# A change to a kernel

A Trainium2 kernel in Tile for eight cores. Each change is traced through the code before it is run; then its result is given, and at the end why.

## The inputs

From the reference program:

~~~python
D_MODEL = 1024
BATCH = 1
SEQ = 256
DEPTH = 2
GRID_W = 64
CTX_LEN = 256
HEAD_DIM = 64
AXIS_DIM = HEAD_DIM // 2
ROPE_THETA = 10000.0
A_HEADS = 6
A_KV = 2
A_GROUP = A_HEADS // A_KV
C_HEADS = 6
C_KV = 2
C_GROUP = C_HEADS // C_KV
POOL_GROUPS = 4
POOL_CH = 64
POOL_WIDTH = POOL_GROUPS * POOL_CH
POOL_WINDOWS = (2, 4, 8, 16)
WINDOW = 128
Q_BLOCK = 128
BAND = Q_BLOCK + 2 * WINDOW
D_FF = 4 * D_MODEL
N_BRANCH = 3
A_QW = A_HEADS * HEAD_DIM
A_KVW = A_KV * HEAD_DIM
C_QW = C_HEADS * HEAD_DIM
C_KVW = C_KV * HEAD_DIM
IN_SPLITS = (A_QW, A_KVW, A_KVW, C_QW, C_KVW, C_KVW, POOL_WIDTH, D_MODEL, D_MODEL, D_MODEL)
IN_WIDTH = A_QW + 2 * A_KVW + C_QW + 2 * C_KVW + POOL_WIDTH + N_BRANCH * D_MODEL
EPS = 1e-6
NEG = -1e30
kernel_name = "hybrid_prefix_gqa_pool_window_block"
_drawn_inputs = setup_float32
def setup_float32(seed: int = 0) -> dict:
    key = jax.random.key(0)
    ks = jax.random.split(key, 24)
    f32 = jnp.float32
    nrm = lambda k, shp, s: jax.random.normal(k, shp, f32) * s
    return {
        "x": nrm(ks[0], (BATCH, SEQ, D_MODEL), 1.0),
        "c": nrm(ks[1], (BATCH, D_MODEL), 1.0),
        "ctx": nrm(ks[2], (BATCH, CTX_LEN, D_MODEL), 1.0),
        "c_ctx": nrm(ks[3], (D_MODEL,), 1.0),
        "w_ada": nrm(ks[4], (DEPTH, D_MODEL, 6 * D_MODEL), 0.5 * D_MODEL ** -0.5),
        "b_ada": nrm(ks[5], (DEPTH, 6 * D_MODEL), 0.02),
        "norm1": 1.0 + nrm(ks[6], (DEPTH, D_MODEL), 0.1),
        "norm2": 1.0 + nrm(ks[7], (DEPTH, D_MODEL), 0.1),
        "w_in": nrm(ks[8], (DEPTH, D_MODEL, IN_WIDTH), D_MODEL ** -0.5),
        "q_norm_a": 1.0 + nrm(ks[9], (DEPTH, HEAD_DIM), 0.1),
        "k_norm_a": 1.0 + nrm(ks[10], (DEPTH, HEAD_DIM), 0.1),
        "q_norm_c": 1.0 + nrm(ks[11], (DEPTH, HEAD_DIM), 0.1),
        "k_norm_c": 1.0 + nrm(ks[12], (DEPTH, HEAD_DIM), 0.1),
        "sink_c": nrm(ks[13], (DEPTH, C_HEADS), 0.5),
        "w_pool": nrm(ks[14], (DEPTH, POOL_GROUPS, POOL_CH, POOL_CH), POOL_CH ** -0.5),
        "pool_scale": 1.0 + nrm(ks[15], (DEPTH, POOL_WIDTH), 0.1),
        "w_br_a": nrm(ks[16], (DEPTH, A_QW, D_MODEL), A_QW ** -0.5),
        "w_br_b": nrm(ks[17], (DEPTH, POOL_WIDTH, D_MODEL), POOL_WIDTH ** -0.5),
        "w_br_c": nrm(ks[18], (DEPTH, C_QW, D_MODEL), C_QW ** -0.5),
        "w_out": nrm(ks[19], (DEPTH, D_MODEL, D_MODEL), D_MODEL ** -0.5),
        "w_mlp1": nrm(ks[20], (DEPTH, D_MODEL, D_FF), D_MODEL ** -0.5),
        "w_mlp2": nrm(ks[21], (DEPTH, D_FF, D_MODEL), D_FF ** -0.5),
    }
def setup_float32(seed=0):
    import zlib
    import numpy as np
    out = dict(_drawn_inputs(seed))
    spreads = {}
    factors = {'ctx': 3.212,
     'q_norm_a': 8.0,
     'k_norm_a': 8.0,
     'q_norm_c': 8.0,
     'k_norm_c': 8.0,
     'sink_c': 8.0,
     'pool_scale': 2.729}
    for name, (base, spread) in spreads.items():
        noise = np.random.default_rng([zlib.crc32(name.encode()), seed]).standard_normal(out[name].shape)
        drawn = base * np.exp(spread * noise) if base else spread * noise
        out[name] = __import__('jax').numpy.asarray(drawn.astype(out[name].dtype))
    for name, factor in factors.items():
        out[name] = (out[name] * factor).astype(out[name].dtype)
    return out
def setup_inputs():
    return {k: jnp.asarray(v).astype(jnp.bfloat16) for k, v in setup_float32(0).items()}
~~~

## The kernel

This version passes the check below. Parts that the changes do not touch are left out, as marked.

~~~python
import numpy as np
import ml_dtypes
import concourse.bass as bass
from concourse import mybir
A = mybir.ActivationFunctionType
O = mybir.AluOpType
BF = mybir.dt.bfloat16
F32 = mybir.dt.float32
I32 = mybir.dt.int32
AX = mybir.AxisListType.X
ALL = ("core_a", "core_b", "hbm")
EPS = 1e-6
GROUPS = [list(range(8))]
_END = object()
BLK = 128
SINGLE = ("z5", "gtmp", "dgr", "ropeb", "f", "P", "dg", "sqj", "qs", "ks", "kl", "mt", "rsb")
KAPPA = 5.01747
K1 = -3.11107
K0 = 4.35114
def input_shard_spec():
    return {
        "w_br_a": (None, None, ALL),
        "w_br_b": (None, None, ALL),
        "w_br_c": (None, None, ALL),
        "w_out": (None, None, ALL),
        "w_mlp1": (None, None, ALL),
        "w_mlp2": (None, ALL, None),
    }
NF = 128 + 128 + 8 + 8
NB = 128 + 256
def _tables():
# ... lines 32 to 39 left out
    for pid in range(8):
# ... lines 41 to 52 left out
        if is_c:
            ok = (k <= q) if half == 0 else (q <= k)
            tb[pid, :, 0:128] = np.where(ok, 0.0, -1e30)
        w = (2, 4, 8, 16)[grp]
        P = np.zeros((256, 256), np.float64)
# ... lines 58 to 63 left out
            tb[pid, :, 128 + j * 128:256 + j * 128] = Pm[b * BLK:(b + 1) * BLK]
    return tf, tb.astype(ml_dtypes.bfloat16)
def kernel(tc, ins, outs):
    with tc.sbuf_pool(name="sb", bufs=1) as sb, tc.sbuf_pool(name="wk", bufs=2) as wk, \
            tc.psum_pool(name="ps", bufs=7) as ps:
        _Kernel(tc, ins, outs, sb, wk, ps).run()
class _Kernel:
    def __init__(self, tc, ins, outs, sb, wk, ps):
        self.tc, self.nc, self.ins, self.outs = tc, tc.nc, ins, outs
        self.sb, self.wk, self.ps = sb, wk, ps
        self.n = 0
        self.loads = []
    def t(self, shape, dt, name):
        self.n += 1
        return self.sb.tile(shape, dt, name=f"{name}_{self.n}", tag=f"{name}_{self.n}")
    def w(self, shape, dt, tag):
        self.n += 1
        if tag in SINGLE or tag[:-1] in SINGLE:
            return self.sb.tile(shape, dt, name=f"{tag}_{self.n}", tag=tag)
        return self.wk.tile(shape, dt, name=f"{tag}_{self.n}", tag=tag)
    def p(self, cols=512, dt=F32):
        self.n += 1
        return self.ps.tile([128, cols], dt, name=f"ps_{self.n}", tag="b")
    def load(self, out, in_, window=2):
        i = self.nc.sync.dma_start(out=out, in_=in_)
        if len(self.loads) >= window:
            self.tc.add_manual_dep(
                i.ins, self.loads[-window].ins.name,
                mybir.DependencyInfo(mybir.DependencyClass.Sync, mybir.DependencyReason.DATA),
                reason="bounded load queue")
        self.loads.append(i)
        return i
    def rsqrt_steps(self, V, shape, tag):
        v = self.nc.vector
        y0 = self.w(shape, F32, tag + "y")
        a = self.w(shape, F32, tag + "a")
        w = self.w(shape, F32, tag + "w")
        q = self.w(shape, F32, tag + "q")
        y = self.w(shape, F32, tag + "r")
        v.tensor_scalar(y0[:].bitcast(I32), V.bitcast(I32), -0.5, float(0x5F300000), O.mult, O.add)
        yield
        v.tensor_tensor(a[:], y0[:], y0[:], O.mult)
        yield
        v.tensor_tensor(w[:], a[:], V, O.mult)
        yield
        v.scalar_tensor_tensor(q[:], w[:], K1, w[:], O.add, O.mult)
        yield
        v.scalar_tensor_tensor(y[:], q[:], K0, y0[:], O.add, O.mult)
        return y
    def rsqrt(self, V, shape, tag):
        g = self.rsqrt_steps(V, shape, tag)
        while True:
            try:
                next(g)
            except StopIteration as e:
                return e.value
    def load_first(self):
        nc, ins = self.nc, self.ins
        tf, tb = _tables()
        tfd, tbd = nc.inline_tensor(tf, name="tabf"), nc.inline_tensor(tb, name="tabb")
        idd = nc.inline_tensor(np.eye(128).astype(ml_dtypes.bfloat16), name="ident")
        self.xin = []
        for s in range(2):
            self.xin.append(self.sb.tile([128, 2, 1024], BF, name="xin%d" % s, tag="xh%d" % s))
        q = nc.scalar
        self.crow = self.t([16, 128], BF, "crow")
        q.dma_start(out=self.crow[0:8, :], in_=ins["c"][:, :].rearrange("o (k p) -> (o k) p", p=128))
        q.dma_start(out=self.crow[8:16, :], in_=ins["c_ctx"][:].rearrange("(k p) -> k p", p=128))
        self.id = self.t([128, 128], BF, "id")
        q.dma_start(out=self.id[:], in_=idd[:, :])
        self.idb = self.id[:]
        z = self.t([128, 1], F32, "actw")
        nc.scalar.activation(z[:], self.ones32[:, 0:1], A.Tanh)
        xv = ins["x"][0].rearrange("(b p) f -> p b f", p=128)
        for b in range(2):
            self.load(self.xin[0][:, b], xv[:, b], 8)
        pid = nc.sync.partition_id()
        self.pid = pid
        self.wadaA = self.t([128, 8, 256], BF, "wadaA")
        wa = ins["w_ada"][:, :, :].rearrange("l (k p) n -> l p k n", p=128)
        self.load(self.wadaA[:], wa[0][:, :, bass.ds(pid * 256, 256)], 8)
        self.rows = self.t([128, 128], BF, "rows")
        q = nc.gpsimd
        q.dma_start(out=self.rows[0:96, :], in_=ins["b_ada"][:, :].rearrange("l (c p) -> (l c) p", p=128))
        q.dma_start(out=self.rows[96:112, :], in_=ins["norm1"][:, :].rearrange("l (c p) -> (l c) p", p=128))
        q.dma_start(out=self.rows[112:128, :], in_=ins["norm2"][:, :].rearrange("l (c p) -> (l c) p", p=128))
        self.tf = self.t([128, NF], F32, "tf")
        self.load(self.tf[:], tfd[bass.ds(pid, 1)].rearrange("o p n -> p (o n)"), 8)
        self.W = [dict(), dict()]
        self.gn = self.t([128, 4, 2, 64], BF, "gn")
        for j, nm in enumerate(("q_norm_a", "q_norm_c", "k_norm_a", "k_norm_c")):
            q.dma_start(out=self.gn[:, j], in_=ins[nm][:, :].unsqueeze(0).to_broadcast([128, 2, 64]))
        self.load_wq(0, 8)
        self.load(self.xin[1][:], ins["ctx"][0].rearrange("(b p) f -> p b f", p=128), 8)
        self.tb = self.t([128, NB], BF, "tb")
        self.load(self.tb[:], tbd[bass.ds(pid, 1)].rearrange("o p n -> p (o n)"), 8)
        self.load_wg(0, 8)
        self.load_small()
    def load_wq(self, l, window=1):
        ins, pid, W = self.ins, self.pid, self.W[l]
        wi = ins["w_in"][l].rearrange("(k p) n -> p k n", p=128)
        br, kv, grp = pid // 4, (pid // 2) % 2, pid // 2
        wq = W["q"] = self.t([128, 8, 384], BF, "wq")
        self.load(wq[:, :, 192:256], wi[:, :, bass.ds(br * 640 + kv * 64 + 384, 64)], window)
        self.load(wq[:, :, 256:320], wi[:, :, bass.ds(br * 640 + kv * 64 + 512, 64)], window)
        i = self.load(wq[:, :, 0:192], wi[:, :, bass.ds(br * 640 + kv * 192, 192)], window)
        if l == 0:
            self.after_ada = i
        self.load(wq[:, :, 320:384], wi[:, :, bass.ds(grp * 64 + 1280, 64)], window)
    def load_wg(self, l, window=1):
        ins, pid, W = self.ins, self.pid, self.W[l]
        wi = ins["w_in"][l].rearrange("(k p) n -> p k n", p=128)
        wg = W["g"] = self.t([128, 3, 8, 128], BF, "wg")
        for j, b in enumerate((0, 2, 1)):
            self.load(wg[:, j], wi[:, :, bass.ds(pid * 128 + 1536 + 1024 * b, 128)], window)
    def load_small(self):
        nc, ins = self.nc, self.ins
        pid = self.pid
        kv, grp = (pid // 2) % 2, pid // 2
        self.sink = self.t([128, 2, 3], BF, "sink")
        self.psc = self.t([128, 2], BF, "psc")
        self.wpool = self.t([64, 2, 64], BF, "wpool")
        with nc.allow_non_contiguous_dma("small"):
            self.load(self.sink[:], ins["sink_c"][:, bass.ds(kv * 3, 3)].unsqueeze(0).to_broadcast([128, 2, 3]), 8)
            for l in range(2):
                self.load(self.wpool[:, l, :], ins["w_pool"][l, bass.ds(grp, 1)].rearrange("o c d -> (o c) d"), 8)
                self.load(self.psc[64:128, l:l + 1], ins["pool_scale"][l, bass.ds(grp * 64, 64)].unsqueeze(1), 8)
        self.xown = []
        for nm in ("x", "ctx"):
            xo = self.t([128, 2, 128], BF, "xo")
            self.load(xo[:], ins[nm][0].rearrange("(b p) f -> p b f", p=128)[:, :, bass.ds(pid * 128, 128)], 8)
            self.xown.append(xo)
    def load_br(self, l, window=1):
        ins, W = self.ins, self.W[l]
        w01 = W["b01"] = self.t([128, 2, 2, 128], BF, "wb01")
        w2 = W["b2"] = self.t([128, 4, 128], BF, "wb2")
        for br, nm in enumerate(("w_br_a", "w_br_c")):
            v = ins[nm][l].rearrange("(kv r) n -> r kv n", r=192)
            self.load(w01[:, br], v[0:128], window)
            self.load(w2[0:64, br * 2:br * 2 + 2], v[128:192], window)
        wb = W["bb"] = self.t([128, 4, 128], BF, "wbb")
        self.load(wb[64:128], ins["w_br_b"][l].rearrange("(g r) n -> r g n", r=64), window)
        wo = W["o"] = self.t([128, 8, 128], BF, "wo")
        self.load(wo[:], ins["w_out"][l].rearrange("(k p) n -> p k n", p=128), window)
    def load_ada(self, l, window):
        wa = self.ins["w_ada"][:, :, :].rearrange("l (k p) n -> l p k n", p=128)
        if l == 0:
            self.wadaB = self.sb.tile([128, 8, 1280], BF, name="wadaB", tag="big")
        c0, c1, base, n = ((0, 512, 2048, 512), (512, 1280, 0, 768))[l]
        for h in range(2):
            self.load(self.wadaB[:, h * 4:h * 4 + 4, c0:c1],
                      wa[l][:, h * 4:h * 4 + 4, bass.ds(self.pid * n + base, n)], window)
    def load_mlp(self, l, window=1):
        ins, W = self.ins, self.W[l]
        if l == 0:
            w1 = self.t([128, 8, 512], BF, "w1")
            w2 = self.t([128, 4, 1024], BF, "w2")
        else:
            big = self.sb.tile([128, 8192], BF, name="wmlp1", tag="big")
            w1 = big[:, 0:4096].rearrange("p (k n) -> p k n", k=8)
            w2 = big[:, 4096:8192].rearrange("p (k n) -> p k n", k=4)
        W["1"], W["2"] = w1, w2
        v = ins["w_mlp1"][l].rearrange("(k p) n -> p k n", p=128)
        for h in range(2):
            self.load(w1[:, h * 4:h * 4 + 4], v[:, h * 4:h * 4 + 4], window)
        v = ins["w_mlp2"][l].rearrange("(k p) n -> p k n", p=128)
        for h in range(2):
            self.load(w2[:, h * 2:h * 2 + 2], v[:, h * 2:h * 2 + 2], window)
    def gather(self, dst, src, pat="R p f -> S p R f", rearrange=None):
        cc = self.cc
        sem = cc.sems[self.sem_i]
        self.sem_i += 1
        if rearrange:
            inc = cc.remote_dma_broadcast_einops(dst, src, remote_sem=sem, rearrange=rearrange)
        else:
            inc = cc.remote_dma_broadcast_einops(dst, src, remote_sem=sem, repeat=pat)
        cc.wait_inc(sem, inc, acquire=[dst])
    def ada_cond(self):
        nc = self.nc
        V, S, T = nc.vector, nc.scalar, nc.tensor
        pt = self.p(1024, BF)
        T.transpose(pt[:, 0:16], self.crow[:], self.idb[0:16, 0:16])
        th = self.t([128, 16], F32, "th")
        S.activation(th[:], pt[:, 0:16], A.Tanh, scale=0.5)
        cs = self.t([128, 16], F32, "cs")
        V.scalar_tensor_tensor(cs[:], th[:], 1.0, pt[:, 0:16], O.add, O.mult)
        self.cT = self.t([128, 16], BF, "cT")
        V.tensor_scalar(self.cT[:], cs[:], 0.5, None, O.mult)
    def ada_setup(self):
        V, T = self.nc.vector, self.nc.tensor
# ... lines 254 to 258 left out
        mA = self.t([128, 4], F32, "mA")
        ma = self.nc.scalar.activation(mA[:], pa[:, 0:4], A.Copy)
        self.tc.add_manual_dep(
            self.after_ada.ins, ma.ins.name,
            mybir.DependencyInfo(mybir.DependencyClass.Sync, mybir.DependencyReason.DATA), reason="exchange first")
        self.gather(self.eA[:], mA[:])
    def ada_vec(self):
        V, T = self.nc.vector, self.nc.tensor
        pr = self.p(1024, BF)
        T.transpose(pr[:, 0:128], self.rows[:], self.idb)
        self.vec = self.t([128, 128], F32, "vec")
        V.tensor_copy(self.vec[:], pr[:, 0:128])
    def ada_rest(self, l):
        S, T = self.nc.scalar, self.nc.tensor
        j0, j1 = ((0, 4), (4, 10))[l]
        pb = self.p()
        for j in range(j0, j1):
            for k in range(8):
                T.matmul(pb[:, 2 * j:2 * j + 2], lhsT=self.wadaB[:, k, j * 128:(j + 1) * 128],
                         rhs=self.cT[:, k::8], start=(k == 0), stop=(k == 7))
        mB = self.t([128, 2 * (j1 - j0)], F32, "mB")
        S.activation(mB[:], pb[:, 2 * j0:2 * j1], A.Copy)
        self.gather(self.eB[l][:], mB[:])
    def ada_own(self):
        V = self.nc.vector
        self.ada = [self.t([128, 96], F32, "ada") for _ in range(2)]
        tmp = self.t([128, 4, 8], F32, "nwtmp")
        self.nw = self.t([128, 4], F32, "nw")
        V.tensor_tensor(tmp[:], self.vec[:, 96:128].rearrange("p (i r) -> p i r", r=8),
                        self.tf[:, 264:272].unsqueeze(1).to_broadcast([128, 4, 8]), O.mult)
        V.reduce_sum(self.nw[:], tmp[:], axis=AX)
        self.g1h, self.gsc2, self.g2, self.gsc1, self.shb = {}, {}, {}, {}, {}
    def ada_vectors(self, l):
        V = self.nc.vector
        n, k0 = ((4, 16), (6, 0))[l]
        e = self.eB[l][:].rearrange("p r (j v) -> p r j v", v=2)
        b = self.vec[:, l * 48 + k0:l * 48 + 48].rearrange("p (r j) -> p r j", r=8).unsqueeze(3)
        V.tensor_tensor(self.ada[l][:, 2 * k0:96].rearrange("p (r j v) -> p r j v", r=8, v=2), e,
                        b.to_broadcast([128, 8, n, 2]), O.add)
        o = self.t([128, 12], F32, "own")
        tmp = self.t([128, 12, 8], F32, "owntmp")
        i0 = k0 // 8
        src = self.ada[l][:].rearrange("p (i r v) -> p i v r", i=6, r=8)
        oh = self.tf[:, 264:272].unsqueeze(1).unsqueeze(1).to_broadcast([128, 6 - i0, 2, 8])
        tv = tmp[:].rearrange("p (i v) r -> p i v r", i=6)[:, i0:]
        V.tensor_tensor(tv, src[:, i0:], oh, O.mult)
        V.reduce_sum(o[:, 2 * i0:12], tmp[:, 2 * i0:12, :], axis=AX)
        nw = self.nw
        g1h = self.g1h[l] = self.t([128, 2], F32, "g1h")
        V.tensor_scalar(g1h[:], o[:, 4:6], 0.5, None, O.mult)
        gs = self.gsc2[l] = self.t([128, 2], F32, "gs2")
        V.tensor_scalar(gs[:], o[:, 8:10], 1.0, nw[:, 2 + l:3 + l], O.add, O.mult)
        self.g2[l] = o[:, 10:12]
        keys = [("sh2_%d" % l, 3)]
        if l == 1:
            gs = self.gsc1[1] = self.t([128, 2], F32, "gs1")
            V.tensor_scalar(gs[:], o[:, 2:4], 1.0, nw[:, 1:2], O.add, O.mult)
            keys.append(("sh1_1", 0))
        for key, i in keys:
            sb = self.shb[key] = self.t([128, 16], BF, "shb")
            V.tensor_copy(sb[:], self.ada[l][:, i * 16:(i + 1) * 16])
    def head_tables(self, l):
        V = self.nc.gpsimd
# ... lines 322 to 342 left out
    def head_tables2(self):
        V = self.nc.vector
# ... lines 345 to 354 left out
    def h0_norm(self, s):
        V, S, T = self.nc.vector, self.nc.scalar, self.nc.tensor
# ... lines 357 to 363 left out
        rs = self.rsqrt(v[:], [128, 2], "r0")
# ... lines 365 to 378 left out
    def own_res(self, s):
        T, S = self.nc.tensor, self.nc.scalar
        po = self.p(1024, BF)
        for b in range(2):
            T.transpose(po[:, b * 128:(b + 1) * 128], self.xown[s][:, b], self.idb)
        xo = self.t([128, 256], F32, "res")
        S.activation(xo[:], po[:, 0:256], A.Copy)
        self.res[s] = xo
    def ada0(self):
        V = self.nc.vector
        a = self.t([128, 16, 2], F32, "ada0")
        V.tensor_tensor(a[:].rearrange("p (r j) v -> p r j v", r=8),
                        self.eA[:].rearrange("p r (j v) -> p r j v", v=2),
                        self.vec[:, 0:16].rearrange("p (r j) -> p r j", r=8).unsqueeze(3).to_broadcast([128, 8, 2, 2]),
                        O.add)
        g = self.t([128, 8, 2], F32, "gsc0")
        V.scalar_tensor_tensor(g[:], a[:, 8:16], 1.0, self.vec[:, 96:104].unsqueeze(2).to_broadcast([128, 8, 2]),
                               O.add, O.mult)
        self.a0, self.g0 = a, g
    def h0_mod(self, s, h):
        V, S = self.nc.vector, self.nc.scalar
        for k in (0, 3, 1, 4, 2, 5, 6, 7):
            src = self.xnT[s][k]
            if k > 2:
                V.tensor_scalar(h[:, k], src, self.g0[:, k, s:s + 1], self.a0[:, k, s:s + 1], O.mult, O.add)
                yield
            else:
                S.activation(h[:, k], src, A.Identity, scale=self.g0[:, k, s:s + 1], bias=self.a0[:, k, s:s + 1])
    def bias_rows(self, l, s, c0, c1):
        S, T = self.nc.scalar, self.nc.tensor
        sh = self.shb["sh1_%d" % l]
        pb = self.p()
        for k in range(8):
            col = s * 1 + 2 * k
            T.matmul(pb[:, 0:c1 - c0], lhsT=sh[:, col:col + 1].to_broadcast([128, 128]),
                     rhs=self.W[l]["q"][:, k, c0:c1], start=(k == 0), stop=(k == 7))
        b = self.t([128, c1 - c0], F32, "brow")
        S.activation(b[:], pb[:, 0:c1 - c0], A.Copy)
        return b
    def proj(self, l, h, kv_only=False):
        T = self.nc.tensor
        W = self.W[l]["q"]
        za, zb = self.p(), self.p()
        if kv_only:
            for b, z in ((0, za), (1, zb)):
                for k in range(8):
                    T.matmul(z[:, 0:128], lhsT=h[:, k, b * 128:(b + 1) * 128], rhs=W[:, k, 192:320],
                             start=(k == 0), stop=(k == 7))
        else:
            for k in range(8):
                T.matmul(za[:, 0:384], lhsT=h[:, k, bass.ds(self.off_m, 128)], rhs=W[:, k, :],
                         start=(k == 0), stop=(k == 7))
            for k in range(8):
                T.matmul(zb[:, 0:192], lhsT=h[:, k, bass.ds(self.off_o, 128)], rhs=W[:, k, 192:384],
                         start=(k == 0), stop=(k == 7))
        return za, zb
    def heads(self, l, s, za, zb, out, rs=None, brow=None, kv_only=False):
        nc = self.nc
        V, S, T = nc.vector, nc.scalar, nc.tensor
        c = "xc"[s]
        n0 = 3 if kv_only else 0
        nu = 64 if kv_only else 128
        vu = self.t([128, 2, 128], BF, "vu")
        out["vu"] = vu
        z5 = self.w([128, 5, 64], F32, "z5" + c)
        if rs is None:
            S.activation(z5[:, 0:4].rearrange("p h d -> p (h d)"), za[:, 0:256], A.Copy)
            S.activation(z5[:, 4], zb[:, 0:64], A.Copy)
            zm, zk1 = z5[:, 0:4].rearrange("p h d -> p (h d)"), z5[:, 4]
        else:
            a = 192 if kv_only else 256
            r0 = 0 if kv_only else 2
            b0 = 0 if kv_only else 192
            w = 64 if kv_only else 256
            V.scalar_tensor_tensor(z5[:, n0:4].rearrange("p h d -> p (h d)"), za[:, 0:w], rs[:, r0:r0 + 1],
                                   brow[:, 0:w] if not kv_only else brow[:, 0:64], O.mult, O.add)
            V.scalar_tensor_tensor(z5[:, 4], zb[:, 0:64], rs[:, r0 + 1:r0 + 2], brow[:, b0:b0 + 64], O.mult, O.add)
            zm, zk1 = z5[:, 0:4].rearrange("p h d -> p (h d)"), z5[:, 4]
        if kv_only and rs is not None:
            zm = z5[:, 0:4].rearrange("p h d -> p (h d)")
        slots = [zm[:, j * 64:(j + 1) * 64] for j in range(4)] + [zk1]
        ss = self.w([128, 5], F32, "ssq" + c)
        jk = self.w([128, 5, 64], BF, "sqj" + c)
        for j in range(n0, 5):
            if rs is not None and j in (1, 4):
                V.scalar_tensor_tensor(jk[:, j], slots[j], 1.0, slots[j], O.mult, O.mult, accum_out=ss[:, j:j + 1])
            else:
                S.activation(jk[:, j], slots[j], A.Square, accum_out=ss[:, j:j + 1])
        f = self.w([128, 5, 64], F32, "f" + c)
        yield "z"
        if s == 1:
            z4 = z5[:]
            if n0 == 0:
                V.tensor_tensor(f[:, 0:3], z5[:, 0:3], self.g5[l][:, 0:1].to_broadcast([128, 3, 64]), O.mult)
                yield
            V.tensor_tensor(f[:, 3:5], z5[:, 3:5], self.g5[l][:, 1:2].to_broadcast([128, 2, 64]), O.mult)
            yield
        else:
            tb = self.w([128, 5, 64], F32, "ropeb")
            V.tensor_tensor(f[:], z5[:], self.ts[l][:], O.mult)
            yield
            for e in range(2):
                V.tensor_tensor(tb[:, :, e::2], z5[:, :, 1 - e::2], self.tx[l][:, :, e::2], O.mult)
                yield
            V.tensor_tensor(f[:], f[:], tb[:], O.add)
        yield "f"
        v = self.w([128, 5], F32, "vq" + c)
        V.tensor_scalar(v[:, n0:5], ss[:, n0:5], KAPPA / 64, KAPPA * EPS, O.mult, O.add)
        yield
        if not kv_only:
            qs = self.w([128, 3, 2, 64], BF, "qs" + c)
            V.tensor_copy(qs[:, :, 0], f[:, 0:3])
            yield
        rq = yield from self.rsqrt_steps(v[:, n0:5], [128, 5 - n0], "rq%d%s" % (n0, c))
        if not kv_only:
            V.tensor_tensor(qs[:, :, 1], f[:, 0:3], qs[:, :, 0], O.subtract)
        yield
        ks = self.w([128, 2, 2, 64], BF, "ks" + c)
        kl = self.w([128, 2, 2, 64], BF, "kl" + c)
        k0 = 3 - n0
        for b in range(2):
            S.activation(ks[:, b], f[:, 3 + b:4 + b].to_broadcast([128, 2, 64]), A.Copy, scale=rq[:, k0 + b:k0 + b + 1])
            yield
        for b in range(2):
# ... lines 503 to 509 left out
        for b in range(2):
            T.transpose(pt[:, 384 + b * 128:512 + b * 128], ks[:, b].rearrange("p a d -> p (a d)"), self.idb)
        if not kv_only:
            pq = self.p(1024, BF)
            qT = self.t([128, 3, 128], BF, "qT")
            for h in range(3):
                T.transpose(pq[:, h * 128:(h + 1) * 128], qs[:, h].rearrange("p a d -> p (a d)"), self.idb)
            out["qT"] = qT
        for b in range(2):
            T.transpose(pt[:, 640 + b * 128:768 + b * 128], kl[:, b].rearrange("p a d -> p (a d)"), self.idb)
        if not kv_only:
            S.activation(qT[:].rearrange("p h t -> p (h t)"), pq[:, 0:384], A.Copy)
        V.tensor_copy(kT[:].rearrange("p h t -> p (h t)"), pt[:, 384:640])
        V.tensor_copy(klT[:].rearrange("p h t -> p (h t)"), pt[:, 640:896])
        out["kT"], out["klT"] = kT, klT
        yield "T"
        if not kv_only:
            sc = self.w([128, 2, 3], F32, "qsc" + c)
            V.tensor_scalar(sc[:, 0], rq[:, 0:3], 0.125, None, O.mult)
            V.tensor_scalar(sc[:, 1], rq[:, 0:3], -0.125, None, O.mult)
            out["sc"] = sc
        for b, z in ((0, za), (1, zb)):
            o0 = (256 if b == 0 else 64) if not kv_only else 64
            if rs is None:
                S.activation(vu[:, b, 0:nu], z[:, o0:o0 + nu], A.Copy)
            else:
                r0 = 0 if kv_only else 2
                bo = 64 if kv_only else 256
                V.scalar_tensor_tensor(vu[:, b, 0:nu], z[:, o0:o0 + nu], rs[:, r0 + b:r0 + b + 1],
                                       brow[:, bo:bo + nu], O.mult, O.add)
        yield "v"
    def gate_steps(self, l, h, pg):
        T = self.nc.tensor
        W = self.W[l]["g"]
        for j in range(3):
            if j % 2 == 0:
                pg.append(self.p())
            d = pg[j // 2][:, (j % 2) * 256:(j % 2 + 1) * 256]
            for k in range(8):
                T.matmul(d, lhsT=W[:, j, k, :], rhs=h[:, k, 0:256], start=(k == 0), stop=(k == 7))
            yield
    def gate_mm(self, l, h):
        pg = []
        self.step(self.gate_steps(l, h, pg), 9)
        return pg
    def gate_act(self, pg, g):
        S = self.nc.scalar
        S.activation(g[:, 0:2], pg[0][:].rearrange("p (j t) -> p j t", j=2), A.Tanh, scale=0.5)
        S.activation(g[:, 2], pg[1][:, 0:256], A.Tanh, scale=0.5)
    def gate_bias(self, l, s):
        T, V = self.nc.tensor, self.nc.vector
        W = self.W[l]["g"]
        sh = self.shb["sh1_%d" % l]
        pb = self.p()
        for j in range(3):
            for k in range(8):
                T.matmul(pb[:, j:j + 1], lhsT=W[:, j, k, :], rhs=sh[:, 2 * k + s:2 * k + s + 1],
                         start=(k == 0), stop=(k == 7))
        bb = self.t([128, 3], F32, "gbias")
        V.tensor_scalar(bb[:], pb[:, 0:3], 0.5, None, O.mult)
        return bb
    def gate_act1(self, pg, g, rsb, bb):
        V, S = self.nc.vector, self.nc.scalar
        dst = [pg[0][:, 0:256], pg[0][:, 256:512], pg[1][:, 0:256]]
        for j in range(3):
            tmp = self.w([128, 256], F32, "gtmp")
            V.tensor_tensor(tmp[:], dst[j], rsb[:], O.mult)
            S.activation(g[:, j], tmp[:], A.Tanh, scale=0.5, bias=bb[:, j:j + 1])
    def attention(self, l, s, q, kvs, use_mask, ot):
        nc = self.nc
        V, S, T = nc.vector, nc.scalar, nc.tensor
# ... lines 581 to 585 left out
        for h in range(3):
            if nk == 4 or h % 2 == 0:
                pS = self.p()
                base = 0
            else:
                base = 256
            for i, kv in enumerate(kvs):
                kT, klT = kv["kT"], kv["klT"]
                if use_mask and i == 0:
                    for b in range(2):
# ... lines 596 to 598 left out
                        if b:
                            T.matmul(d, lhsT=self.idb, rhs=self.tb[:, 0:128], start=False, stop=True)
                else:
                    d = pS[:, base + i * 256:base + (i + 1) * 256]
                    T.matmul(d, lhsT=qT[:, h], rhs=kT[:], start=True, stop=False)
# ... lines 604 to 610 left out
        P = self.w([128, 3, nk * 128], BF, "P" + c)
        lsum = self.w([128, 3], F32, "lsum" + c)
        for h in range(3):
# ... lines 614 to 618 left out
            yield
        V.tensor_tensor(es[:], self.snk[l][:], nm[:], O.add)
        S.activation(ex[:], es[:], A.Exp)
        yield "E"
        lt = self.w([128, 3], F32, "lt" + c)
        V.tensor_tensor(lt[:], lsum[:], ex[:], O.add)
        r = self.w([128, 3], F32, "rl" + c)
        V.reciprocal(r[:], lt[:])
# ... lines 627 to 630 left out
        PT = self.w([128, 4, 384], BF, "PT")
        for kb in range(nk):
# ... lines 633 to 635 left out
                         start=True, stop=True)
            if kb % 2:
                S.activation(PT[:, kb], pp[:, 0:384], A.Copy)
            else:
                V.tensor_copy(PT[:, kb], pp[:, 0:384])
        po = self.p()
        dst = [po[0:64, 0:128], po[64:128, 0:128], po[0:64, 128:256]]
        for h in range(3):
            for kb in range(nk):
                T.matmul(dst[h], lhsT=kvs[kb // 2]["vu"][:, kb % 2, 0:64], rhs=PT[:, kb, h * 128:(h + 1) * 128],
                         start=(kb == 0), stop=(kb == nk - 1))
        V.tensor_copy(ot[:, 0:128], po[:, 0:128])
        S.activation(ot[0:64, 128:256], po[0:64, 128:256], A.Copy)
    def pool_branch(self, l, vu, ot):
        g = self.pool_steps(l, vu, ot)
        self.step(g, 9)
    def pool_steps(self, l, vu, ot):
        V, S, T = self.nc.vector, self.nc.scalar, self.nc.tensor
        pp = self.p()
        for b in range(2):
            T.matmul(pp[0:64, 0:128], lhsT=vu[:, b, 64:128], rhs=self.tb[:, 128 + b * 128:256 + b * 128],
                     start=(b == 0), stop=(b == 1))
        pd = self.w([64, 128], BF, "pooled")
        V.tensor_copy(pd[:], pp[0:64, 0:128])
        yield
        pm = self.p()
        T.matmul(pm[64:128, 0:128], lhsT=self.wpool[:, l], rhs=pd[:], start=True, stop=True)
        V.tensor_scalar(ot[64:128, 128:256], pm[64:128, 0:128], self.pscf[64:128, l:l + 1], None, O.mult)
        yield
    def merge(self, l, s, eo, g):
        V, T = self.nc.vector, self.nc.tensor
        W = self.W[l]
        ys = []
        for br in range(2):
# ... lines 670 to 674 left out
            y = self.w([128, 256], BF, "yac%d" % br)
            V.scalar_tensor_tensor(y[:], g[:, br], 1.0, d, O.add, O.mult)
            ys.append(y)
        pb = self.p()
        for gi in range(4):
            T.matmul(pb[:, 0:256], lhsT=W["bb"][64:128, gi], rhs=eo[64:128, 2 * gi:2 * gi + 2, 128:256],
                     start=(gi == 0), stop=(gi == 3))
        y0 = self.w([128, 256], BF, "y0")
        V.tensor_tensor(y0[:], ys[0][:], ys[1][:], O.add)
        yb = self.w([128, 256], BF, "yb_")
        V.scalar_tensor_tensor(yb[:], g[:, 2], 1.0, pb[:, 0:256], O.add, O.mult)
        y = self.t([128, 256], BF, "y")
        V.tensor_tensor(y[:], y0[:], yb[:], O.add)
        return y
    def send_h(self, x, gsc):
        nc = self.nc
        V, S, T = nc.vector, nc.scalar, nc.tensor
        pay = self.t([128, 260], BF, "pay")
        sq = self.w([128, 256], BF, "sqx")
        S.activation(sq[:], x, A.Square)
        V.tensor_scalar(pay[:, 0:256], x, gsc, None, O.mult)
        pq = self.p()
        for b in range(2):
            T.matmul(pq[:, b:b + 1], lhsT=sq[:, b * 128:(b + 1) * 128], rhs=self.ones[:, 0:1], start=True, stop=True)
        V.tensor_copy(pay[:, 256:260].bitcast(F32), pq[:, 0:2])
        return pay
    def recv_steps(self, eh, need_mo, out):
        V = self.nc.vector
        st = eh[:, :, 256:260].bitcast(F32)
        ss = self.w([128, 4], F32, "sst")
        n = 2
        if need_mo:
            n = 4
            V.reduce_sum(ss[:, 2:3], st[:, :, bass.ds(self.half, 1)].rearrange("p r b -> p b r"), axis=AX)
            yield
            V.reduce_sum(ss[:, 3:4], st[:, :, bass.ds(self.other, 1)].rearrange("p r b -> p b r"), axis=AX)
            yield
        V.reduce_sum(ss[:, 0:2], st.rearrange("p r b -> p b r"), axis=AX)
        yield
        v = self.w([128, 4], F32, "vt")
        V.tensor_scalar(v[:, 0:n], ss[:, 0:n], KAPPA / 1024, KAPPA * EPS, O.mult, O.add)
        yield
        out["v"] = v
        out["rs"] = yield from self.rsqrt_steps(v[:, 0:n], [128, n], "rt%d" % n)
    def bcast_rs(self, rs, square=False):
        V, S, T = self.nc.vector, self.nc.scalar, self.nc.tensor
        dg = self.w([128, 2, 128], F32, "dgr")
        for b in range(2):
            if square:
                V.tensor_scalar(dg[:, b], self.idb, rs[:, b:b + 1], rs[:, b:b + 1], O.mult, O.mult)
            else:
                V.tensor_scalar(dg[:, b], self.idb, rs[:, b:b + 1], None, O.mult)
        pr = self.p()
        T.matmul(pr[:, 0:256], lhsT=self.ones32[:], rhs=dg[:], start=True, stop=True)
        rsb = self.w([128, 256], F32, "rsq" if square else "rsb")
        S.activation(rsb[:], pr[:, 0:256], A.Copy)
        return rsb
    def w_out(self, l, s, ey):
        V, T = self.nc.vector, self.nc.tensor
        po = self.p()
        for k in range(8):
            T.matmul(po[:, 0:256], lhsT=self.W[l]["o"][:, k], rhs=ey[:, k], start=(k == 0), stop=(k == 7))
        x = self.t([128, 256], F32, "res")
        V.scalar_tensor_tensor(x[:], po[:, 0:256], self.g1h[l][:, s:s + 1], self.res[s][:], O.mult, O.add)
        self.res[s] = x
    def mlp_bias(self, l):
        S, T = self.nc.scalar, self.nc.tensor
        W1 = self.W[l]["1"]
        sh = self.shb["sh2_%d" % l]
        pb = self.p()
        for k in range(8):
            T.matmul(pb[0:2, :], lhsT=sh[:, 2 * k:2 * k + 2], rhs=W1[:, k, :], start=(k == 0), stop=(k == 7))
        bb = self.t([2, 512], BF, "mbias")
        S.activation(bb[:], pb[0:2, :], A.Copy)
        return bb
    def mlp1(self, l, s, eh, bb):
        V, S, T = self.nc.vector, self.nc.scalar, self.nc.tensor
        W1 = self.W[l]["1"]
        r = {}
        self.step(self.recv_steps(eh, False, r), 99)
        sv = self.svz[s]
        V.scalar_tensor_tensor(sv[:, :, s], r["v"][:, 0:2], 1.0 / KAPPA, r["rs"][:], O.mult, O.mult)
        h1 = self.w([128, 4, 256], BF, "h1")
        svr = self.w([2, 256], BF, "svr")
        d = []
        def mm(m):
            d.append(self.p()[:, 0:256])
            for k in range(8):
                T.matmul(d[m], lhsT=W1[:, k, m * 128:(m + 1) * 128], rhs=eh[:, k, 0:256], start=(k == 0), stop=False)
        def post(m):
            T.matmul(d[m], lhsT=bb[:, m * 128:(m + 1) * 128], rhs=svr[:], start=False, stop=True)
            q = self.w([128, 256], BF, "mr")
            S.activation(q[:], d[m], A.Relu)
            V.tensor_tensor(h1[:, m], q[:], q[:], O.mult)
        mm(0)
        mm(1)
        pr = self.p()
        for b in range(2):
            T.matmul(pr[0:2, b * 128:(b + 1) * 128], lhsT=sv[:, b], rhs=self.idb, start=True, stop=True)
        S.activation(svr[:], pr[0:2, 0:256], A.Copy)
        post(0)
        post(1)
        mm(2)
        post(2)
        mm(3)
        post(3)
        return h1, r["rs"]
    def mlp2(self, l, h1):
        V, S, T = self.nc.vector, self.nc.scalar, self.nc.tensor
        W2 = self.W[l]["2"]
        part = self.w([128, 8, 256], BF, "part")
        for f in range(0, 8, 2):
            pp = self.p()
            for g in range(2):
                for m in range(4):
                    T.matmul(pp[:, g * 256:(g + 1) * 256], lhsT=W2[:, m, (f + g) * 128:(f + g + 1) * 128],
                             rhs=h1[:, m], start=(m == 0), stop=(m == 3))
            dst = part[:, f:f + 2].rearrange("p g t -> p (g t)")
            if f % 4:
                S.activation(dst, pp[:], A.Copy)
            else:
                V.tensor_copy(dst, pp[:])
        return part
    def reduce(self, l, s, ep, rsb):
        V, T = self.nc.vector, self.nc.tensor
        pr = self.p()
        for k in range(8):
            T.matmul(pr[:, 0:256], lhsT=self.idb, rhs=ep[:, k], start=(k == 0), stop=(k == 7))
        t = self.w([128, 256], F32, "mt")
        V.tensor_tensor(t[:], pr[:, 0:256], rsb[:], O.mult)
        x = self.t([128, 256], F32, "res")
        V.scalar_tensor_tensor(x[:], t[:], self.g2[l][:, s:s + 1], self.res[s][:], O.mult, O.add)
        self.res[s] = x
    def merge_send(self, l, s, E, g):
        y = self.merge(l, s, E["o", l, s], g)
        self.gather(E["y", l, s], y[:])
    def out_send(self, l, s, E):
        self.w_out(l, s, E["y", l, s])
        pay = self.send_h(self.res[s][:], self.gsc2[l][:, s:s + 1])
        self.gather(E["h", l, s][:].bitcast(I32), pay[:].bitcast(I32))
    def reduce_send(self, s, E, rsb):
        self.reduce(0, s, E["p", 0, s], rsb)
        pay = self.send_h(self.res[s][:], self.gsc1[1][:, s:s + 1])
        self.gather(E["n", 0, s][:].bitcast(I32), pay[:].bitcast(I32))
    def warm(self, n):
        for _ in range(n):
            self.nc.tensor.matmul(self.wup[:], lhsT=self.wu[:, 0:128], rhs=self.wu[:], start=True, stop=True)
    @staticmethod
    def weave(*gens):
        gens = [iter(g) for g in gens]
        while gens:
            gens = [g for g in gens if next(g, _END) is not _END]
    def run(self):
        nc, tc = self.nc, self.tc
        V, S, T = nc.vector, nc.scalar, nc.tensor
# ... lines 830 to 838 left out
        bufs = [self.eA[:], self.eB[0][:], self.eB[1][:]]
        def eb(cols):
            b = self.t([128, 8, cols], BF, "ex")
            bufs.append(b[:])
            return b
        sl = [[eb(260) for _ in range(3)] for _ in range(2)]
        E = {}
# ... lines 846 to 857 left out
        self.ones32 = self.t([128, 128], F32, "ones32")
        self.wu = self.t([128, 512], BF, "wu")
        nc.gpsimd.memset(self.wu[:], 1.0)
        V.memset(self.ones32[:], 1.0)
        V.memset(self.ones[:], 1.0)
        self.svz = [self.t([128, 2, 2], BF, "svz") for _ in range(2)]
        for s in range(2):
            nc.gpsimd.memset(self.svz[s][:], 0.0)
        self.wup = self.ps.tile([128, 512], F32, name="wup", tag="wup", bufs=1)
        self.load_first()
        self.load_ada(0, 8)
        self.load_br(0, 8)
        self.load_mlp(0, 4)
        self.load_ada(1, 1)
        self.load_wq(1)
        self.load_wg(1)
        self.load_br(1)
        self.load_mlp(1)
        self.sem_i = 0
        eng = mybir.EngineType
        with tc.collective(replica_groups=GROUPS, shared_outs=bufs, sems=18) as cc, \
                tc.manual_schedule(engines={eng.PE, eng.DVE, eng.Activation}):
            self.cc = cc
            self.body(E, eF)
        out = self.outs[0]
        nc.sync.dma_start(out=out[0].rearrange("(b p) f -> p b f", p=128),
                          in_=eF.rearrange("p b r f -> p b (r f)"))
    @staticmethod
    def step(g, n=1):
        for _ in range(n):
            next(g, None)
    @staticmethod
    def until(label, *gens):
        while True:
            for i, g in enumerate(gens):
                r = next(g, _END)
                if i == 0 and (r is _END or r == label):
                    return
    def body(self, E, eF):
        V, S, T = self.nc.vector, self.nc.scalar, self.nc.tensor
        step, until = self.step, self.until
        self.warm(7)
        nx, ncx = self.h0_norm(0), self.h0_norm(1)
        self.ada_cond()
        self.warm(6)
        step(nx, 2)
        self.ada_setup()
        self.warm(5)
        step(nx)
        self.ada_vec()
        self.warm(7)
        self.head_tables(0)
        self.ada0()
        h = [self.sb.tile([128, 8, 256], BF, name="h0_%d" % s, tag="xh%d" % s) for s in range(2)]
        step(self.h0_mod(0, h[0]), 9)
        step(ncx)
        zx = self.proj(0, h[0])
        self.warm(4)
        step(ncx)
        step(ncx)
        self.warm(6)
        qx, qc = {}, {}
        hx = self.heads(0, 0, *zx, qx)
        until("z", hx)
        until("f", hx)
        mc = self.h0_mod(1, h[1])
        until(None, mc)
        until("s", hx, mc)
        step(mc, 9)
        zc = self.proj(0, h[1])
        until("T", hx)
        pgx = self.gate_mm(0, h[0])
        hc = self.heads(0, 1, *zc, qc)
        until("z", hc)
        until("v", hx)
        until("s", hc)
        self.head_tables2()
        self.head_tables(1)
        gs = [self.t([128, 3, 256], BF, "gate") for _ in range(2)]
        self.gate_act(pgx, gs[0])
        ox, oc = self.t([128, 256], BF, "ot"), self.t([128, 256], BF, "ot")
        px, pc = self.pool_steps(0, qx["vu"], ox), self.pool_steps(0, qc["vu"], oc)
        step(px)
        self.warm(6)
        until("T", hc)
        until("v", hc)
        step(px)
        self.warm(3)
        ax, ac = self.attention(0, 0, qx, [qx, qc], True, ox), self.attention(0, 1, qc, [qc], False, oc)
        until("S", ax)
        until("S", ac)
        gg = self.gate_steps(0, h[1], pgc := [])
        step(gg, 2)
        until("E", ax)
        step(ac)
        step(gg)
        until("D", ax)
        self.gate_act(pgc, gs[1])
        step(ax, 9)
        self.gather(E["o", 0, 0], ox[:])
        step(pc)
        until("E", ac)
        step(pc)
        self.ada_rest(0)
        self.warm(4)
        until("D", ac)
        step(ac, 9)
        self.gather(E["o", 0, 1], oc[:])
        self.own_res(0)
        self.own_res(1)
        self.ada_own()
        self.ada_vectors(0)
        self.warm(6)
        self.merge_send(0, 0, E, gs[0])
        self.warm(3)
        self.merge_send(0, 1, E, gs[1])
        self.warm(5)
        self.out_send(0, 0, E)
        bb = self.mlp_bias(0)
        self.out_send(0, 1, E)
        self.ada_rest(1)
        self.warm(6)
        h1x, rsx = self.mlp1(0, 0, E["h", 0, 0], bb)
        h1c, rsc = self.mlp1(0, 1, E["h", 0, 1], bb)
        part = self.mlp2(0, h1x)
        self.gather(E["p", 0, 0], part[:], rearrange="R p S f -> S p R f")
        rx2 = self.bcast_rs(rsx, True)
        rc2 = self.bcast_rs(rsc, True)
        self.ada_vectors(1)
        part = self.mlp2(0, h1c)
        self.gather(E["p", 0, 1], part[:], rearrange="R p S f -> S p R f")
        self.reduce_send(0, E, rx2)
        brow = self.bias_rows(1, 0, 0, 384)
        browc = self.bias_rows(1, 1, 192, 320)
        self.reduce_send(1, E, rc2)
        eh, ehc = E["n", 0, 0], E["n", 0, 1]
        gb = self.gate_bias(1, 0)
        rx, rc = {}, {}
        step(self.recv_steps(eh, True, rx), 99)
        rs = rx["rs"]
        zx = self.proj(1, eh)
        pg = []
        gg = self.gate_steps(1, eh, pg)
        qx, qc = {}, {}
        hx = self.heads(1, 0, *zx, qx, rs=rs, brow=brow)
        until("z", hx)
        step(gg)
        zc = self.proj(1, ehc, kv_only=True)
        rcg = self.recv_steps(ehc, False, rc)
        until("s", hx, rcg)
        step(rcg, 99)
        hc = self.heads(1, 1, *zc, qc, rs=rc["rs"], brow=browc, kv_only=True)
        until("T", hx)
        until("z", hc)
        step(gg, 9)
        until("s", hc, hx)
        mb = self.mlp_bias(1)
        until("T", hc)
        until("v", hc)
        step(hx, 9)
        ot = self.t([128, 256], BF, "ot")
        g = self.t([128, 3, 256], BF, "gate")
        ax = self.attention(1, 0, qx, [qx, qc], True, ot)
        until("S", ax)
        pp = self.pool_steps(1, qx["vu"], ot)
        until("E", ax)
        rsb = self.bcast_rs(rs)
        step(pp, 9)
        until("D", ax)
        self.warm(14)
        step(ax, 9)
        self.gather(E["o", 1, 0], ot[:])
        self.gate_act1(pg, g, rsb, gb)
        self.warm(10)
        self.merge_send(1, 0, E, g)
        self.warm(13)
        self.out_send(1, 0, E)
        self.warm(13)
        h1x, rsx = self.mlp1(1, 0, E["h", 1, 0], mb)
        part = self.mlp2(1, h1x)
        self.gather(E["p", 1, 0], part[:], rearrange="R p S f -> S p R f")
        rx2 = self.bcast_rs(rsx, True)
        self.warm(8)
        self.reduce(1, 0, E["p", 1, 0], rx2)
        xb = self.t([128, 256], BF, "xb")
# ... lines 1043 to 1050 left out
~~~

## The check

Each version is built for the chip and then run in the instruction-level simulator with its race detector on. The run must end, and the outputs must be finite and agree with the reference within bounds. A version can fail by a data race, a semaphore race, a deadlock, NaN or inf, wrong values, a read of memory that it has not written, or a refusal by the build. The simulator fills memory that was never written with NaN and refuses most reads of bytes that still belong to an earlier tile. Tile gives a tile its slot at its first write; tiles of one tag take their slots in the order in which the code first writes them, while other ready work may be reordered; a deadlock over slots is found when the kernel is built.

## Change 1, to the kernel above

~~~diff
--- before.py
+++ after.py
@@ -73,6 +73,7 @@
         self.sb, self.wk, self.ps = sb, wk, ps
         self.n = 0
         self.loads = []
+        self.after = None
     def t(self, shape, dt, name):
         self.n += 1
         return self.sb.tile(shape, dt, name=f"{name}_{self.n}", tag=f"{name}_{self.n}")
@@ -86,6 +87,13 @@
         return self.ps.tile([128, cols], dt, name=f"ps_{self.n}", tag="b")
     def load(self, out, in_, window=2):
         i = self.nc.sync.dma_start(out=out, in_=in_)
+        if self.after is not None:
+            self.tc.add_manual_dep(
+                i.ins, self.after.ins.name,
+                mybir.DependencyInfo(mybir.DependencyClass.Sync, mybir.DependencyReason.DATA),
+                reason="behind an exchange")
+            self.after = None
+            self.loads = []
         if len(self.loads) >= window:
             self.tc.add_manual_dep(
                 i.ins, self.loads[-window].ins.name,
@@ -160,15 +168,20 @@
         self.load_wg(0, 8)
         self.load_small()
     def load_wq(self, l, window=1):
+        for _ in self.wq_steps(l, window):
+            pass
+    def wq_steps(self, l, window):
         ins, pid, W = self.ins, self.pid, self.W[l]
         wi = ins["w_in"][l].rearrange("(k p) n -> p k n", p=128)
         br, kv, grp = pid // 4, (pid // 2) % 2, pid // 2
         wq = W["q"] = self.t([128, 8, 384], BF, "wq")
         self.load(wq[:, :, 192:256], wi[:, :, bass.ds(br * 640 + kv * 64 + 384, 64)], window)
         self.load(wq[:, :, 256:320], wi[:, :, bass.ds(br * 640 + kv * 64 + 512, 64)], window)
+        yield
         i = self.load(wq[:, :, 0:192], wi[:, :, bass.ds(br * 640 + kv * 192, 192)], window)
         if l == 0:
             self.after_ada = i
+        yield
         self.load(wq[:, :, 320:384], wi[:, :, bass.ds(grp * 64 + 1280, 64)], window)
     def load_wg(self, l, window=1):
         ins, pid, W = self.ins, self.pid, self.W[l]
@@ -645,7 +658,7 @@
                 T.matmul(dst[h], lhsT=kvs[kb // 2]["vu"][:, kb % 2, 0:64], rhs=PT[:, kb, h * 128:(h + 1) * 128],
                          start=(kb == 0), stop=(kb == nk - 1))
         V.tensor_copy(ot[:, 0:128], po[:, 0:128])
-        S.activation(ot[0:64, 128:256], po[0:64, 128:256], A.Copy)
+        self.last = S.activation(ot[0:64, 128:256], po[0:64, 128:256], A.Copy)
     def pool_branch(self, l, vu, ot):
         g = self.pool_steps(l, vu, ot)
         self.step(g, 9)
@@ -684,7 +697,7 @@
         yb = self.w([128, 256], BF, "yb_")
         V.scalar_tensor_tensor(yb[:], g[:, 2], 1.0, pb[:, 0:256], O.add, O.mult)
         y = self.t([128, 256], BF, "y")
-        V.tensor_tensor(y[:], y0[:], yb[:], O.add)
+        self.last = V.tensor_tensor(y[:], y0[:], yb[:], O.add)
         return y
     def send_h(self, x, gsc):
         nc = self.nc
@@ -696,7 +709,7 @@
         pq = self.p()
         for b in range(2):
             T.matmul(pq[:, b:b + 1], lhsT=sq[:, b * 128:(b + 1) * 128], rhs=self.ones[:, 0:1], start=True, stop=True)
-        V.tensor_copy(pay[:, 256:260].bitcast(F32), pq[:, 0:2])
+        self.last = V.tensor_copy(pay[:, 256:260].bitcast(F32), pq[:, 0:2])
         return pay
     def recv_steps(self, eh, need_mo, out):
         V = self.nc.vector
@@ -867,12 +880,8 @@
         self.load_first()
         self.load_ada(0, 8)
         self.load_br(0, 8)
-        self.load_mlp(0, 4)
-        self.load_ada(1, 1)
-        self.load_wq(1)
-        self.load_wg(1)
-        self.load_br(1)
-        self.load_mlp(1)
+        self.load_mlp(0, 8)
+        self.load_ada(1, 8)
         self.sem_i = 0
         eng = mybir.EngineType
         with tc.collective(replica_groups=GROUPS, shared_outs=bufs, sems=18) as cc, \
@@ -963,20 +972,29 @@
         until("D", ac)
         step(ac, 9)
         self.gather(E["o", 0, 1], oc[:])
+        self.after = self.last
+        wq1 = self.wq_steps(1, 2)
+        step(wq1)
         self.own_res(0)
         self.own_res(1)
         self.ada_own()
         self.ada_vectors(0)
-        self.warm(6)
+        self.warm(5)
         self.merge_send(0, 0, E, gs[0])
-        self.warm(3)
+        self.warm(2)
         self.merge_send(0, 1, E, gs[1])
+        self.after = self.last
+        step(wq1, 9)
+        self.ada_rest(1)
         self.warm(5)
         self.out_send(0, 0, E)
+        self.out_send(0, 1, E)
+        self.after = self.last
+        self.load_wg(1, 2)
+        self.load_br(1, 2)
+        self.load_mlp(1, 2)
         bb = self.mlp_bias(0)
-        self.out_send(0, 1, E)
-        self.ada_rest(1)
-        self.warm(6)
+        self.warm(3)
         h1x, rsx = self.mlp1(0, 0, E["h", 0, 0], bb)
         h1c, rsc = self.mlp1(0, 1, E["h", 0, 1], bb)
         part = self.mlp2(0, h1x)
@@ -992,6 +1010,7 @@
         self.reduce_send(1, E, rc2)
         eh, ehc = E["n", 0, 0], E["n", 0, 1]
         gb = self.gate_bias(1, 0)
+        self.warm(5)
         rx, rc = {}, {}
         step(self.recv_steps(eh, True, rx), 99)
         rs = rx["rs"]
@@ -1007,8 +1026,6 @@
         until("s", hx, rcg)
         step(rcg, 99)
         hc = self.heads(1, 1, *zc, qc, rs=rc["rs"], brow=browc, kv_only=True)
-        until("T", hx)
-        until("z", hc)
         step(gg, 9)
         until("s", hc, hx)
         mb = self.mlp_bias(1)
@@ -1024,7 +1041,7 @@
         rsb = self.bcast_rs(rs)
         step(pp, 9)
         until("D", ax)
-        self.warm(14)
+        self.warm(4)
         step(ax, 9)
         self.gather(E["o", 1, 0], ot[:])
         self.gate_act1(pg, g, rsb, gb)
~~~

### Trace

1. The hunks, in order.
   - `__init__`: adds `self.after = None`.
   - `load`: if `self.after` is set, the new DMA gets a Sync edge on it, and both `self.after` and `self.loads` are cleared.
   - `load_wq` becomes a wrapper over the generator `wq_steps`, which has two yields. Tile `wq` is [128, 8, 384].
   - `attention`, `merge`, `send_h`: each last instruction is stored in `self.last`.
   - `run`: `load_mlp(0)` and `load_ada(1)` get window 8. The layer-1 loads of wq, wg, br and mlp leave `run`.
   - `body`, layer 0: those loads return behind exchanges. `ada_rest(1)` moves ahead of `out_send(0, 0)`, `mlp_bias(0)` moves behind `out_send(0, 1)`, and warm counts change.
   - `body`, layer 1: `warm(5)` is added, `until("T", hx)` and `until("z", hc)` are removed before `step(gg, 9)`, and `warm(14)` becomes `warm(4)`.

2. Do the new edges form a cycle? `i` depends on `self.after`, the same argument order as the bounded queue edge.
   - First use: `self.after = self.last` follows `step(ac, 9)`, so it names the activation that writes `ot[0:64, 128:256]` in layer 0, stream 1.
   - Second use: the `y` add of `merge_send(0, 1)`.
   - Third use: the `tensor_copy` into `pay[:, 256:260]` of `out_send(0, 1)`.

   Each named instruction is written earlier than the load, and none needs a layer-1 weight. No cycle arises from these edges.

3. Are all four pieces of wq written? The first `step(wq1)` creates `W[1]["q"]` and loads columns 192:256 and 256:320. `step(wq1, 9)` loads 0:192, then 320:384, and then ends. The union is 0:384. After each reset `self.loads` is `[]`, so with window 2 the second load of a pair has length 1 and indexes nothing. For layer 0 the wrapper's `for` drains the generator, so `self.after_ada` is set before `ada_setup` uses it.

4. Does any reader come before its moved writer? `bias_rows(1, ...)` is the first reader of `W[1]["q"]`, and `gate_bias(1, 0)` of `W[1]["g"]`. Layer-1 `merge`, `w_out` and `mlp_bias(1)` come later still. All follow the three load calls in the text.

5. Does the shared tag `big` break? `wadaB` and `wmlp1` have one slot. `ada_rest(0)` reads columns 0:512 and `ada_rest(1)` reads 512:1280. Both now stand ahead of `load_mlp(1, 2)`, so the slot passes on after readers that wait on nothing from layer-1 MLP weights. `load_ada(1, 8)` still fills 512:1280 in `run`.

6. Do the collective semaphores shift wrongly? The eB[1] exchange now takes an earlier `sem_i` than E["h", 0, 0]. Each gather still takes its own entry, and the number of gathers is unchanged. `ada_vectors(1)` still follows it.

7. The removed waits reorder PSUM use. The pool has `bufs=7` for tag `b`; `wup` takes the eighth bank. PE, DVE and Activation are under `manual_schedule`, so their written order is taken as fixed. Layer 1, tiles live in that order:
   - `proj(1, eh)`: za and zb of x. Both are read again at the end of `heads` by the `vu` write, after `yield "T"`. Live: 2.
   - The first `step(gg)`, j = 0: pg[0], read only in `gate_act1`, after attention. Live: 3.
   - `proj(1, ehc, kv_only=True)`: za and zb of ctx, read at "z" and again for `vu`. Live: 5.
   - `until("s", hx, rcg)`: hx stops before its transposes. `recv_steps` takes no PSUM tile. Live: 5.

8. Old order from here: `until("T", hx)` writes `pt` and `pq = self.p(1024, BF)`. That makes 7 of 7, which fits. Both are evacuated before "T", leaving 5. `until("z", hc)` adds none. `step(gg, 9)` then adds pg[1], making 6. Next, `until("s", hc, hx)` lets hx finish "v" and free its za and zb.

9. New order: `step(gg, 9)` comes first. j = 1 uses the second half of pg[0]; j = 2 appends and writes pg[1]. Live: 6. In `until("s", hc, hx)` the first `next(hc)` reaches "z", which frees nothing because both ctx tiles are still needed for `vu`. Then hx resumes: the ks transposes write `pt` (live 7), and the q transposes need `pq` (live 8).

10. Can anything free a slot before the first write of `pq`?
    - x za and zb: released by hx's `vu`, which follows "T".
    - ctx za and zb: released by hc's `vu`, reached through `until("v", hc)`, later in the text.
    - pg[0] and pg[1]: released by `gate_act1`, after attention.
    - `pt`: its last reader is the copy of `pt[:, 640:896]`, filled by the kl transposes, which stand behind the `pq` transposes on PE.

    Every holder's release lies behind the instruction that wants the slot. With PE order fixed, that is a closed wait.

11. One qualification: the creation of `pt` lies in a left-out line of `heads`. Its printed use (columns 384 to 896, a bf16 transpose target evacuated to kT and klT) matches the `self.p(1024, BF)` idiom used for `pq`, `pr` and `po`. If it were a view of an existing bank, the count would be exactly 7. The printed lines do not settle that.

12. Remaining places. `ada_rest(1)` holds one bank until its copy and stands where few are live. `mlp_bias(0)` behind `out_send(0, 1)` is likewise short. The warm matmuls write only `wup` and read `wu`, memset beforehand. Removing `until("z", hc)` loses no data: `until("s", hc, hx)` drives hc through "z" itself.

13. Weighing: the loads, the `big` slot and the exchanges close. The first fault is the eighth live PSUM tile in layer 1, met when the schedule is built. The likely result is a slot deadlock, with the unseen `pt` line as the main doubt.

Verdict before the run: it deadlocks (chance of passing: 27 in 100).

### Result

The version deadlocked.

~~~text
concourse.bass_interp.DeadlockException: Deadlock detected!
Tile ps_343_1554 (needed by I-1556, InstMatmult from kernel.py::529) is waiting for a slot of tag 'b' of pool 'ps' (bufs=7); all of that tag's slots are held by ps_307_1426, ps_308_1427, ps_314_1456, ps_315_1465, ps_316_1466, ps_334_1531, ps_340_1549.
If the tiles on a line above must be live at the same time, raise bufs= for their tag or give some of them another tag.
Core 0, ins I-1557, InstMatmult from kernel.py::529 deadlocked waiting for instruction I-1556, InstMatmult from kernel.py::529 to start in instruction I-1557
Core 0, ins I-1558, InstMatmult from kernel.py::529 deadlocked waiting for instruction I-1556, InstMatmult from kernel.py::529 to start in instruction I-1558
Core 0, ins I-1559, InstMatmult from kernel.py::532 deadlocked waiting for instruction I-1558, InstMatmult from kernel.py::529 to start in instruction I-1559
Core 0, ins I-1560, InstMatmult from kernel.py::532 deadlocked waiting for instruction I-1559, InstMatmult from kernel.py::532 to start in instruction I-1560
Core 0, ins I-1561, InstActivation from kernel.py::534 deadlocked waiting for instruction I-1557, InstMatmult from kernel.py::529 to complete in instruction I-1561
Core 0, ins I-1561, InstActivation from kernel.py::534 deadlocked waiting for instruction I-1556, InstMatmult from kernel.py::529 to complete in instruction I-1561
Core 0, ins I-1562, InstTensorCopy from kernel.py::535 deadlocked waiting for instruction I-1559, InstMatmult from kernel.py::532 to complete in instruction I-1562
Core 0, ins I-1562, InstTensorCopy from kernel.py::535 deadlocked waiting for instruction I-1560, InstMa
~~~

## Trying a fix

Steps 9 and 10 found it: `ps_343_1554` is `pq`, wanted by I-1556. Holders 307, 308 and 315, 316 are za and zb of x and ctx; 314, 334 are `pg`. The numbering makes 340 `pt`, settling step 11. `until("T", hx)` must again precede `step(gg, 9)`.

~~~diff
--- before.py
+++ after.py
@@ -1027,4 +1027,5 @@
         step(rcg, 99)
         hc = self.heads(1, 1, *zc, qc, rs=rc["rs"], brow=browc, kv_only=True)
+        until("T", hx)
         step(gg, 9)
         until("s", hc, hx)
~~~

With five tiles live, `pt` and `pq` make seven, and both are evacuated before "T". `pg[1]` then makes six, and the x `vu` writes release two before hc takes its own `pt`. The removed `until("z", hc)` stays out, since reaching "z" takes no PSUM tile. What remains is a fault that the build stop hid, in the moved loads or the earlier `ada_rest(1)` exchange; the printed lines show none, so a pass is likely. Chance of passing: 84 in 100.

The patched version passed the check.

The pass confirms that no other fault stood behind this one for the check; the patched version was not run on a chip. The patch cures the fault by restoring one of the two removed waits, and gives up having `gg`'s last matmuls ahead of x's transposes. "must again precede" is too strong: by the count, `step(gg, 9)` placed after `until("s", hc, hx)` also fits. That placement was not run.

## Why change 1 failed

The deciding rule is that the seven slots of one tag stay held until each tile's last use, and when all seven are held and every holder's release has to wait, by its data or its own engine's fixed order, for the request or for work fixed behind it on its engine, no slot ever comes free. It rests on the code and the message. Before the change, `until("T", hx)` protected these lines: `pt` and `pq` were the sixth and seventh tiles, evacuated before `pg[1]` was first written.

On a chip. The build stops while the instructions are being ordered, so no program exists and nothing reaches a chip.

The trace in hindsight. Steps 9 and 10 decided it, with the count begun in step 7. Step 11 left open whether `pt` was its own tile or a view, and the numbers in the message settle that it holds a slot. Steps 7 and 9 also rested on left-out lines for where "s" is yielded and where `pt` is made, and the same numbers agree with both. The message named no second fault, and the patched version met none in the check.

To carry over. When a change reorders generators that hold PSUM tiles across yields under a manual schedule, recount the live tiles of the tag at each new first write, and check that some holder's last reader stands before the write that needs a slot.
